# A change to a kernel

A Trainium2 kernel in Tile. Each change is traced through the code before it is run; then its result is given, and at the end why.

## The inputs

From the reference program:

~~~python
D_MODEL = 1024
BATCH = 1
SEQ = 2048
DEPTH = 1
SSM_WIDTH = 512
SSM_GROUP = 16
SSM_GROUPS = SSM_WIDTH // SSM_GROUP
SSM_STATE = 64
ATT_HEADS = 8
ATT_HEAD_DIM = 64
ATT_WIDTH = ATT_HEADS * ATT_HEAD_DIM
KV_LATENT = 128
IDX_HEADS = 4
IDX_HEAD_DIM = 64
TOPK_MAX = 256
Q_BLOCK = 128
FFN_HIDDEN = ((-(-8 * D_MODEL // 3) + 255) // 256) * 256
IN_SIZES = (SSM_WIDTH, ATT_WIDTH, KV_LATENT, IDX_HEADS * IDX_HEAD_DIM, IDX_HEAD_DIM, IDX_HEADS, D_MODEL, D_MODEL)
D_IN = sum(IN_SIZES)
EPS = 1e-6
kernel_name = "hybrid_s5_dsa_swiglu_adaln"
~~~

The reference program's inputs, by name, type and shape:

~~~text
x: float32 [1, 2048, 1024]
c: float32 [1, 1024]
w_mod: float32 [1, 1024, 6144]
b_mod: float32 [1, 6144]
norm1_g: float32 [1, 1024]
w_in: float32 [1, 1024, 3524]
ssm_a_re: float32 [1, 32, 64]
ssm_a_im: float32 [1, 32, 64]
ssm_log_dt: float32 [1, 32]
ssm_b_re: float32 [1, 32, 64, 16]
ssm_b_im: float32 [1, 32, 64, 16]
ssm_c_re: float32 [1, 32, 16, 64]
ssm_c_im: float32 [1, 32, 16, 64]
ssm_d: float32 [1, 512]
w_ssm_glu: float32 [1, 512, 2048]
b_ssm_glu: float32 [1, 2048]
kv_norm_g: float32 [1, 128]
idx_k_norm_g: float32 [1, 64]
w_uk: float32 [1, 128, 8, 64]
w_uv: float32 [1, 128, 8, 64]
w_attn_proj: float32 [1, 512, 1024]
w_out: float32 [1, 1024, 1024]
norm2_g: float32 [1, 1024]
w_ffn_gate: float32 [1, 1024, 2816]
w_ffn_up: float32 [1, 1024, 2816]
w_ffn_down: float32 [1, 2816, 1024]
final_g: float32 [1024]
~~~

## The kernel

This version passes the check below. Parts that the changes do not touch are left out, as marked.

~~~python
import math
from contextlib import ExitStack
from itertools import cycle
import concourse.bass as bass
import concourse.tile as tile
from concourse import mybir
F32 = mybir.dt.float32
F32R = mybir.dt.float32r
BF = mybir.dt.bfloat16
I32 = mybir.dt.int32
U32 = mybir.dt.uint32
AF = mybir.ActivationFunctionType
OP = mybir.AluOpType
PSUM = bass.MemoryType.PSUM
N = 2048
D = 1024
DIN = 3524
HID = 2816
EPS = 1e-6
FILL = -3.0e38
MASK = -1.0e30
NSEL = 256
O_XS, O_Q, O_CKV, O_QI, O_KI, O_GA, O_GB = 0, 512, 1024, 1152, 1408, 1476, 2500
RSSM = (0, 0.0)
KP = 1
# ... lines 26 to 40 stand in the diff
PN = 4
AGES = (2, 4)
CAP = 7.8907
FL = 3
MB = 'abc'
HN = (4, 3, 2)
TN = (3, 3, 3)
NL = (11, 7, 6, 5)
NN = (4, 7, 4, 3)
UU = 0
# ... lines 51 to 57 stand in the diff
        nc = tc.nc
        self.V, self.A, self.G, self.T, self.S = nc.vector, nc.scalar, nc.gpsimd, nc.tensor, nc.sync
        self.qT = scratch("qT", (4, 128, N), F32)
        self.cT = scratch("cT", (128, N), F32)
        self.sga = scratch("sga", (8, 128, N), F32)
        self.sgb = scratch("sgb", (8, 128, N), F32)
        self.xcd = scratch("xcd", (2, 128, 32 * 128), F32)
        self.qid = scratch("qid", (2, 128, N), F32)
        self.opd = scratch("opd", (8, 128, 4, 2, 512), F32)
        self.etd = scratch("etd", (16, 128, 2, 512), F32)
# ... lines 68 to 73 stand in the diff
        self.hp = scratch("hp", (7, HID // 256, 128, 2, 512), F32)
        self.ud = scratch("ud", (2, 128, 8, 2, 512), F32)
    def big(self, shape, name, dt=F32R):
        return self.pool.tile(shape, dt, name=name, tag="p8")
    def half(self, shape, name, dt=F32):
        return self.pool.tile(shape, dt, name=name, tag="h4")
    def qtr(self, shape, name, dt=F32):
        return self.pool.tile(shape, dt, name=name, tag="q2")
    def sm(self, shape, name, dt=F32):
        return self.pool.tile(shape, dt, name=name, tag="sm")
    def bank(self, tag, name, shape=(128, 512)):
        return self.psum.tile(list(shape), F32, name=name, tag=next(self.kinds[tag]))
    def mm(self, ps, lhsT, rhs, start, stop):
        self.T.matmul(ps, lhsT, rhs, start=start, stop=stop)
    def mm3(self, ps, ah, al, bh, bl, start, stop):
        self.mm(ps, ah, bh, start, False)
        self.mm(ps, ah, bl, False, False)
        self.mm(ps, al, bh, False, stop)
    def tr(self, out, in_):
        self.T.transpose(out, in_, self.ident)
    def lo(self, out, src, hi, eng=None):
        (eng or self.V).tensor_tensor(out, src, hi.bitcast(F32), op=OP.subtract)
    def rsqrt(self, ss, inv_n, n):
        for r in self.rsqrt_steps(ss, inv_n, n):
            pass
        return r
    def rsqrt_steps(self, ss, inv_n, n):
        V = self.V
        v = self.sm([128, n], "rs_v")
        i = self.sm([128, n], "rs_i", I32)
        r = self.sm([128, n], "rs_r")
        t = self.sm([128, n], "rs_t")
        V.tensor_scalar(v, ss, inv_n, EPS, op0=OP.mult, op1=OP.add)
        yield r
        V.tensor_scalar(i, v.bitcast(I32), 1, None, op0=OP.logical_shift_right)
        yield r
        V.tensor_scalar(r.bitcast(I32), i, -1.0, float(0x5F3759DF), op0=OP.mult, op1=OP.add)
# ... lines 111 to 118 left out
    def store(self, dst, src, delay=8.0):
        self.stores.append((self.now + delay, dst, src))
        self.stores.sort(key=lambda s: s[0])
# ... lines 122 to 124 left out
    def flush(self, t=1e9):
        while self.stores and self.stores[0][0] <= t:
            _, dst, src = self.stores.pop(0)
            self.S.dma_start(dst, src)
    def consts(self, pool):
        V, G, S, ins = self.V, self.G, self.S, self.ins
        jp = self.qtr([128, 128], "jp", I32)
        G.iota(jp, pattern=[[1, 128]], base=0, channel_multiplier=-1)
        self.shift = pool.tile([128, 240], F32, name="shift")
# ... lines 134 to 140 stand in the diff
        self.ccols = pool.tile([128, 80], F32, name="ccols")
        self.g1 = self.ccols[:, 64:72]
        self.g2 = self.ccols[:, 72:80]
        self.bm = self.ccols[:, 0:48]
# ... lines 145 to 151 stand in the diff
        self.gs1 = pool.tile([128, 8], F32, name="gs1")
        self.sh1 = pool.tile([128, 8], F32, name="sh1")
        self.gs2 = pool.tile([128, 8], F32, name="gs2")
        self.sh2 = pool.tile([128, 8], F32, name="sh2")
        self.gate1 = pool.tile([128, 8], F32, name="gate1")
        self.gate2 = pool.tile([128, 8], F32, name="gate2")
        self.R8 = pool.tile([128, 32], F32, name="R8")
# ... lines 159 to 164 stand in the diff
        for r, n, name in ((0, 48, "b_mod"), (48, 16, "b_ssm_glu"), (64, 8, "norm1_g"), (72, 8, "norm2_g")):
            S.dma_start(t[r:r + n], ins[name].rearrange("o (k p) -> (o k) p", p=128))
        S.dma_start(self.kvg, ins["kv_norm_g"].rearrange("o p -> p o"))
        for s in range(2):
            S.dma_start(self.ikg[s * 64:s * 64 + 64], ins["idx_k_norm_g"].rearrange("o p -> p o"))
        yield
        ps = self.bank("x", "cps", (128, 80))
        self.T.transpose(ps, t, self.ident[:80, :80])
        V.tensor_copy(self.ccols, ps)
        yield
    def mod_first(self):
        V, S, A = self.V, self.S, self.A
        wm = self.ins["w_mod"][0]
        ps = [self.bank(tag, "mps") for tag in ("mm", "s", "mm", "s")]
        quarters = [slice(c * 512, (c + 1) * 512) for c in range(4)]
        W = [self.big([128, 2048], "mw", F32) for _ in range(8)]
# ... lines 181 to 191 left out
        row = self.big([128, 2048], "mrow", F32)
        pc = self.bank("x", "mpc")
        for x in [(acc, self.ones)] + [(W[k], self.cond[:, k:k + 1]) for k in range(MD, 6)]:
            for q, cs in enumerate(quarters):
                self.mm(ps[q][:1], x[1], x[0][:, cs], x[0] is acc, False)
        for q, cs in enumerate(quarters):
            for k in (6, 7):
                self.mm(ps[q][:1], self.cond[:, k:k + 1], W[k][:, cs], False, k == 7)
            with self.tc.high_priority(200):
                (V.tensor_copy if q % 2 else A.copy)(row[:1, cs], ps[q][:1])
                for j in range(4 * q, 4 * q + 4):
                    self.T.transpose(pc[:, j:j + 1], row[:1, j * 128:(j + 1) * 128], self.ident[:1, :1])
# ... lines 204 to 208 left out
    def mod_acc(self, c0, n):
        V, S = self.V, self.S
        wm = self.ins["w_mod"][0]
        tile = self.half if n == 1024 else self.big
# ... lines 213 to 218 left out
        nxt = [load(0), load(1)]
        for k in range(8):
            nxt.append(load(k + 2))
            if n == 1024:
                yield 2
            wt = nxt.pop(0)
# ... lines 225 to 230 left out
    def mod_cols(self, acc, o, n, bcol, tag):
        ps = self.bank(tag, "mps")
        for j in range(n):
            self.mm(ps[:, j:j + 1], acc[:, o + j * 128:o + (j + 1) * 128], self.ones[:, 0:1], True, True)
# ... lines 235 to 237 left out
    def row(self, out, cols, tag):
        for c in range(2):
            ps = self.bank(tag, "rps")
# ... lines 241 to 255 left out
    def row_norm(self, i):
# ... lines 257 to 260 left out
        ss = self.sm([128, 2], "ss")
# ... lines 262 to 272 left out
        ps = self.bank(tag, "xps", (128, 2, 256))
# ... lines 274 to 277 left out
    def alloc_u(self, c, n8):
        U, P = [], []
# ... lines 280 to 305 left out
    def build_u(self, i, c, n8, gs, sh, tag, ahead):
        V, A, G = self.V, self.A, self.G
        self.alloc_u(c, n8)
        U = self.U[c]
        for x in range(2):
            cs = slice(x * 256, (x + 1) * 256)
            more = x == 0 or ahead
# ... lines 313 to 362 left out
    def proj(self, W, c, evac, beside=()):
        it = iter(beside)
        ps = self.bank("mm", "pps")
        U = self.U[c]
# ... lines 367 to 391 left out
    def main_A(self, order, n8, eng):
# ... lines 393 to 396 left out
        todo = [[(hf, kind, j, o) for kind in kinds for j, o in enumerate(cols[kind])] for hf, kinds in order]
        flat = [t[3] for seg in todo for t in seg]
# ... lines 399 to 403 left out
        w.append(self.wsplit(raws.pop(0), eng))
        yield None
        def weights(i):
            raws.append(raw(i + 2))
            r = raws.pop(0)
            with self.tc.high_priority(UW):
                w.append(self.wsplit(r, eng) if r is not None else None)
            return w.pop(0)
# ... lines 412 to 414 left out
        for x, seg in enumerate(todo):
            n = len(seg)
            last = x + 1 == len(todo)
            first, then = self.load_u(1, 0) if x == 2 else build(x, 1, 0, False), ()
# ... lines 419 to 421 left out
            W = {}
            for y, (i, c) in enumerate(seq):
                left = len(seq) - y
                if left == TN[x] and not last:
                    then = self.load_u(0, n8) if x else build(1, 0, n8, True)
                if y == 2 * HN[x]:
                    self.seg = x
                if i not in W:
                    W[i] = weights(done + i)
                hf, kind, j, _ = seg[i]
                for t in self.proj(W[i], c, lambda c, ps: getattr(self, "ev_" + kind)(hf, j, c, ps),
                                   first if y < HN[x] else then):
# ... lines 434 to 448 left out
        while self.queue:
            self.run_later()
    def ev_kiwi(self, hf, j, c, ps):
        V, A = self.V, self.A
        t0 = hf * 1024 + c * 512
        if t0 == 0:
            self.K1 = self.big([128, N], "K1")
            self.K2 = self.big([128, N], "K2")
        raw = self.qtr([128, 512], "kraw")
        A.copy(raw, ps)
        def first():
# ... lines 460 to 466 stand in the diff
                A.activation(kn[:, t, 0], pt[:, t, :64], AF.Square, accum_out=ss[:, t:t + 1])
            rs = self.rsqrt(ss, 1.0 / 64, 4)
            for t in range(4):
                for s in range(2):
                    V.tensor_scalar(kn[:, t, s], pt[:, t, :64], rs[:, t:t + 1], None, op0=OP.mult)
            def second():
                pk = self.bank("x", "kpk")
                for t in range(4):
                    self.tr(pk[:, t * 128:(t + 1) * 128], kn[:, t].rearrange("p s d -> p (s d)"))
                k1, k2 = self.K1[:, t0:t0 + 512], self.K2[:, t0:t0 + 512]
                A.activation(k1, pk, AF.Copy, scale=self.ikg[:, 0:1])
                V.scalar_tensor_tensor(k2, pk, self.ikg[:, 0:1], k1.bitcast(F32), op0=OP.mult, op1=OP.subtract)
            self.later(2, second)
        self.later(1, first)
    def ev_qi(self, hf, j, c, ps):
        t0 = hf * 1024 + c * 512
        o = self.qtr([128, 512], "qio")
        self.A.copy(o, ps)
        self.A.dma_start(self.qid[j, :, t0:t0 + 512], o)
        if j == 1 and c == 1:
            self.later(2, lambda: setattr(self, "ready", hf + 1))
    def ev_xs(self, hf, j, c, ps):
        A, V = self.A, self.V
# ... lines 490 to 495 left out
        def chunks():
            xc = self.half([128, 8, 8, 16], "xc")
            xv = xsT.rearrange("p (c i) -> p i c", i=8)
            for b in range(2):
                pt = self.bank("x", "xcp", (128, 4, 128))
                for r in range(4):
                    self.tr(pt[:, r], xv[:, 7 - (4 * b + r)])
                V.tensor_copy(xc[:, :, 4 * b:4 * b + 4, :].rearrange("p g r c -> p r g c"),
                              pt.rearrange("p r (g c) -> p r g c", c=16))
            self.store(self.xcd[hf, :, j * 1024:(j + 1) * 1024], xc.rearrange("p g r c -> p (g r c)"))
        self.later(1, chunks)
    def split_q(self, qe, qo, ps, scale):
        V, A = self.V, self.A
        lo, hi = slice(0, 64), slice(64, 128)
        A.activation(qe[lo], ps[lo], AF.Copy, scale=scale)
        A.activation(qo[hi], ps[hi], AF.Copy, scale=scale)
        V.scalar_tensor_tensor(qe[hi], ps[lo], scale, qe[lo].bitcast(F32), op0=OP.mult, op1=OP.subtract)
        V.scalar_tensor_tensor(qo[lo], ps[hi], scale, qo[hi].bitcast(F32), op0=OP.mult, op1=OP.subtract)
    def ev_ckv(self, hf, j, c, ps):
        V, A = self.V, self.A
        t0 = hf * 1024 + c * 512
        raw = self.qtr([128, 512], "craw")
        A.copy(raw, ps)
        def first():
            pt = self.bank("x", "cpt", (128, 4, 128))
            for t in range(4):
                self.tr(pt[:, t], raw[:, t * 128:(t + 1) * 128])
            ss = self.sm([128, 4], "css")
            cn = self.qtr([128, 4, 128], "cn")
            for t in range(4):
                A.activation(cn[:, t], pt[:, t], AF.Square, accum_out=ss[:, t:t + 1])
            rs = self.rsqrt(ss, 1.0 / 128, 4)
            for t in range(4):
                V.tensor_scalar(cn[:, t], pt[:, t], rs[:, t:t + 1], None, op0=OP.mult)
            def second():
                pk = self.bank("x", "cpk")
                for t in range(4):
                    self.tr(pk[:, t * 128:(t + 1) * 128], cn[:, t])
                co = self.qtr([128, 512], "co")
                A.activation(co, pk, AF.Copy, scale=self.kvg[:, 0:1])
                A.dma_start(self.cT[:, t0:t0 + 512], co)
            self.later(2, second)
        self.later(1, first)
    def ev_q(self, hf, j, c, ps):
        t0 = hf * 1024 + c * 512
        o = self.qtr([128, 512], "qo")
        self.A.activation(o, ps, AF.Copy, scale=0.125)
        self.A.dma_start(self.qT[j, :, t0:t0 + 512], o)
    def ev_g(self, dst, hf, j, c, ps):
        t0 = hf * 1024 + c * 512
        o = self.qtr([128, 512], "go")
        self.A.activation(o, ps, AF.Sigmoid)
        self.A.dma_start(dst[j, :, t0:t0 + 512], o)
# ... lines 549 to 552 left out
    def select0(self):
        V = self.V
        cm = self.qtr([128, 256], "cmb", BF)
        V.memset(cm[:, :128], 0.0)
        V.tensor_scalar(cm[:, 128:], self.causal, 0.0, MASK, op0=OP.is_lt, op1=OP.mult)
        self.S.dma_start(self.md[0], cm[:, 128:])
        self.S.dma_start(self.md[1], cm)
    def index_load(self, b):
        raw = self.qtr([128, 2, 128], "qraw")
        self.S.dma_start(raw, self.qid[:, :, b * 128:(b + 1) * 128].rearrange("m p t -> p m t"))
        self.qpre[b] = raw
    def index_split(self, b):
        raw = self.qpre[b]
# ... lines 566 to 572 stand in the diff
            self.index_load(b)
            yield 2.5
            self.index_split(b)
        q = self.qpre.pop(b)
        if then is not None:
            self.index_load(then)
        SC = self.half([128, 1024], "SC") if W <= 1024 else self.big([128, 2048], "SC", F32)
        lag = None
        for k0 in range(0, W, 512):
            n = min(512, W - k0)
            for h in range(4):
                ps = self.bank("s", "sps")
                self.mm(ps[:, :n], q[:, h], self.K1[:, k0:k0 + n], True, False)
                self.mm(ps[:, :n], q[:, h], self.K2[:, k0:k0 + n], False, True)
                r = self.qtr([128, 512], "rl")[:, :n]
# ... lines 588 to 742 stand in the diff
        natn = iter(range(16))
        def nat(name):
            i = next(natn)
            return natp[i // 8][:, i % 8]
        are, aim = nat("are"), nat("aim")
        ldt = self.sm([32, 1], "ldt")
# ... lines 749 to 751 left out
        dt = self.sm([32, 1], "dt")
        A.activation(dt, ldt, AF.Exp)
        mag = nat("mag")
        A.activation(mag, are, AF.Exp, scale=dt[:, 0:1])
# ... lines 756 to 760 left out
        V.tensor_scalar(n, n, magic, None, op0=OP.add)
        V.tensor_scalar(n, n, magic, None, op0=OP.subtract)
# ... lines 763 to 767 left out
        A.activation(hs, ang, AF.Sin, scale=0.5)
        V.tensor_tensor(cs, hs, hs, op=OP.mult)
# ... lines 770 to 773 left out
        V.tensor_tensor(lre, mag, cs, op=OP.mult)
        V.tensor_tensor(lim, mag, sn, op=OP.mult)
        den, t1, l1 = nat("den"), nat("t1"), nat("l1")
        V.tensor_tensor(den, are, are, op=OP.mult)
        V.tensor_tensor(t1, aim, aim, op=OP.mult)
        V.tensor_tensor(den, den, t1, op=OP.add)
        V.reciprocal(den, den)
        V.tensor_scalar(l1, lre, -1.0, None, op0=OP.add)
        V.tensor_tensor(cre, l1, are, op=OP.mult)
        V.tensor_tensor(t1, lim, aim, op=OP.mult)
        V.tensor_tensor(cre, cre, t1, op=OP.add)
        V.tensor_tensor(cre, cre, den, op=OP.mult)
        V.tensor_tensor(cim, lim, are, op=OP.mult)
        V.tensor_tensor(t1, l1, aim, op=OP.mult)
        V.tensor_tensor(cim, cim, t1, op=OP.subtract)
        V.tensor_tensor(cim, cim, den, op=OP.mult)
        V.tensor_copy(src[:, :, 64:], src[:, :, :64])
        src2 = self.qtr([32, 3, 128], "psrc2")
        for i, x in enumerate((cs, sn, mag)):
# ... lines 793 to 795 left out
        ps = self.bank("x", "prp", (128, 16, 32))
        for i in range(4):
            self.T.transpose(ps[:, i], src[:, i], self.ident[:32, :32])
        for i in range(3):
            self.T.transpose(ps[:, 4 + i], src2[:, i], self.ident[:32, :32])
        P = self.qtr([128, 7, 32], "ssmP")
        V.tensor_copy(P, ps[:, :7])
        yield 3
        sg = self.sm([128, 1], "sg")
# ... lines 805 to 810 left out
        V.tensor_copy(self.PR[:, 1], P[:, 0])
        V.tensor_copy(self.PI[:, 1], P[:, 1])
# ... lines 813 to 834 left out
        F = self.qtr([128, 8, 2, 32], "ssmF")
# ... lines 836 to 842 left out
        self.E16 = self.big([128, 4, 32, 16], "E16", F32)
# ... lines 844 to 893 left out
    def ssm_ops(self):
        V, A, G, S = self.V, self.A, self.G, self.S
# ... lines 896 to 914 left out
        W = inputs(0)
        yield 3.3
        for bt in range(8):
# ... lines 918 to 929 left out
            W = None
# ... lines 931 to 933 left out
            pt = self.bank("s", "Tps", (128, 8, 4, 16))
            for i in range(8):
                self.mm(pt[:, i], self.shift[:, i * 16:i * 16 + 128], nst, True, True)
            tf = self.qtr([128, 4, 128], "Tf")
# ... lines 938 to 941 left out
            if bt < 7:
                W = inputs(bt + 1)
# ... lines 944 to 948 left out
        G, S = self.G, self.S
# ... lines 950 to 966 left out
        self.E16 = None
        yield from self.ssm_ops()
    def main_ssm(self):
        V, A, G, S = self.V, self.A, self.G, self.S
# ... lines 971 to 1015 left out
        def u_rot(p):
            pu = ups.pop(p)
            Z = zs[p] = self.half([128, 2, 2, 256], "sZ")
# ... lines 1019 to 1021 left out
        def scan(p):
# ... lines 1023 to 1028 left out
            P = Ps[p] = self.half([128, 2, 2, 256], "sP")
# ... lines 1030 to 1032 left out
        def p_split(p):
            P = Ps.pop(p)
# ... lines 1035 to 1037 left out
        def y_mm(p):
            yps[p] = py = self.bank("mm", "syp", (128, 2, 256))
            x, ph = xhl.pop(p), phl.pop(p)
            for g in range(2):
                T = op[p // 2, 0][:, :, 2 * (p % 2) + g]
# ... lines 1043 to 1091 left out
    def main_glu(self):
        V, A, G, S = self.V, self.A, self.G, self.S
# ... lines 1094 to 1125 left out
        for hf in range(2):
            for j in range(8):
                wn = self.wsplit(r) if r is not None else None
                r = raw(hf * 8 + j + 2)
                for t in range(2):
                    cs = slice(t * 512, (t + 1) * 512)
                    ts = slice(hf * 1024 + t * 512, hf * 1024 + (t + 1) * 512)
# ... lines 1133 to 1135 left out
                    for s, ps in ((1, pg), (0, pv)):
                        ss = slice(s * 128, (s + 1) * 128)
# ... lines 1138 to 1156 left out
        V = self.V
# ... lines 1158 to 1172 left out
    def att_init(self):
        V, A, G, S, ins = self.V, self.A, self.G, self.S, self.ins
# ... lines 1175 to 1181 left out
        self.C = [self.big([128, N], "C") for _ in range(2)]
        for t in range(4):
            ts = slice(t * 512, (t + 1) * 512)
# ... lines 1185 to 1189 left out
    def att_masks(self):
        mask = {}
        for a in range(7, 16):
# ... lines 1193 to 1195 left out
            for b in pack:
                W = (b + 1) * 128
# ... lines 1198 to 1202 left out
    def attention(self, tail, then):
        V, A, G, S, ins = self.V, self.A, self.G, self.S, self.ins
        C, UK, UV, mask = self.C, self.UK, self.UV, {}
        keys, vals = {}, {}
        first = True
        def prep_v(p):
            Vt = [[self.half([128, 8, 128], "Vt", F32R) for _ in range(2)] for _ in range(2)]
            for t in range(4):
# ... lines 1211 to 1220 left out
                for e in range(2):
                    v = Vt[e][t // 2][:, 4 * (t % 2):4 * (t % 2) + 4]
                    hi = v[:, :, e * 64:e * 64 + 64]
# ... lines 1224 to 1229 left out
        def prep_k(h):
            K = [[self.half([128, 1024], "K", F32R) for _ in range(2)] for _ in range(2)]
            Q = self.big([128, N], "Qh")
# ... lines 1233 to 1237 left out
            for t in range(4):
                ts = slice(t * 512, (t + 1) * 512)
# ... lines 1240 to 1264 left out
        def scores():
            for i in range(128):
                h, b = divmod(i, 16)
                W = (b + 1) * 128
                first, end = group(b)
# ... lines 1270 to 1274 left out
                P = pages[h, end][:, o:o + W]
# ... lines 1276 to 1279 left out
                sm = self.sm([128, 2], "sum")
# ... lines 1281 to 1321 left out
        def value(u, kp):
            h, m = units[u]
            P = (Ps[2 * u], Ps[2 * u + 1])
# ... lines 1325 to 1347 left out
            def product():
# ... lines 1349 to 1355 left out
                if kt == last:
                    del outs[u]
                    def store():
                        e = h % 2
                        a, b = slice(e * 64, e * 64 + 64), slice(64 - e * 64, 128 - e * 64)
                        ot = self.qtr([128, 2, 256], "ot")
                        A.copy(ot[a, 1], po[b])
                        A.copy(ot[a, 0], po[a])
                        G.tensor_tensor(ot[a, 0], ot[a, 0], ot[a, 1], op=OP.add)
                        S.dma_start(self.od[h // 2, a, m * 256:(m + 1) * 256], ot[a, 0])
# ... lines 1366 to 1373 left out
        def low():
# ... lines 1375 to 1386 left out
        first = False
        sc = scores()
# ... lines 1389 to 1391 left out
        for u, (h, m) in enumerate(units):
            if m == 0:
                nxt = chain(h + 1) if h < 7 else tail()
# ... lines 1395 to 1414 left out
        while lows or prods:
            low = list(lows)
# ... lines 1417 to 1471 left out
    def load_g(self, e, j):
        if j == 8:
            e, j = e + 1, 0
        if e < 8:
            ts = slice(e * 256, (e + 1) * 256)
# ... lines 1477 to 1483 left out
    def merge(self):
        V, A, G, S, ins = self.V, self.A, self.G, self.S, self.ins
        WO, AP_ = self.WO, self.AP_
        def project(e):
            o = self.osp.pop(e)
            M = [[self.half([128, 4, 256], "M", F32R) for _ in range(2)] for _ in range(2)]
# ... lines 1490 to 1539 left out
        rest = (x for w in self.wo for x in w)
# ... lines 1541 to 1556 left out
    def ffn_input(self, e, xs):
        V, A, G = self.V, self.A, self.G
        ss = self.sm([128, 2], "fss")
# ... lines 1560 to 1575 left out
        for k in range(4):
# ... lines 1577 to 1585 left out
            T = self.qtr([128, 4, 128], "ut")
# ... lines 1587 to 1622 left out
        V, G, A = self.V, self.G, self.A
# ... lines 1624 to 1633 left out
                V.tensor_tensor(x, A12, R[w, "S"][:, 1], op=OP.subtract)
# ... lines 1635 to 1640 left out
    def ffn_up(self):
        V, A, G = self.V, self.A, self.G
        np_ = HID // 256
        seq = [(hf, j, p, w) for hf in range(2) for j in range(np_) for p in range(7) for w in range(2)]
        self.X, self.xr, parts = {}, {}, {}
        C, T, Z, M, H = {}, {}, {}, {}, {}
# ... lines 1647 to 1694 left out
        L = FL
# ... lines 1696 to 1725 left out
        self.X = None
# ... lines 1727 to 1729 left out
    def ffn_down(self):
        V, A, G, S, ins = self.V, self.A, self.G, self.S, self.ins
# ... lines 1732 to 1739 left out
        raws, parts, acc, T2 = {}, {}, {}, {}
        ss = self.qtr([128, 16, 2], "fss")
# ... lines 1742 to 1853 left out
        for n, (p, j) in enumerate(seq):
# ... lines 1855 to 1862 left out
            for x, (hf, i) in enumerate(pairs):
                ts = slice(i * 128, (i + 1) * 128)
# ... lines 1865 to 1869 left out
        for hf in range(2):
# ... lines 1871 to 1873 left out
            def split_a(hf, j):
                As.append(split_b(rawa.pop((hf, j))))
            for j in range(nj):
                if hf == 0:
                    if j + 3 < nj:
                        rawb[j + 3], rawa[0, j + 3] = last_b(j + 3), last_a(0, j + 3)
                    B.append(split_b(rawb.pop(j)))
                else:
                    rawa.setdefault((1, j), None)
                if rawa.get((hf, j)) is None:
                    rawa[hf, j] = last_a(hf, j)
                split_a(hf, j)
                if hf == 0:
                    for i in range(4):
                        ts = slice(i * 128, (i + 1) * 128)
                        self.mm3(ps[i], As[j][:, 0, ts], As[j][:, 1, ts], B[j][:, 0], B[j][:, 1], j == 0, j == nj - 1)
# ... lines 1890 to 1897 left out
            else:
                for i in range(4):
                    ts = slice(i * 128, (i + 1) * 128)
                    o = self.psum.tile([128, 512], F32, name="dps", tag="bbca"[i])
                    for j in range(nj):
                        self.mm3(o, As[j][:, 0, ts], As[j][:, 1, ts], B[j][:, 0], B[j][:, 1], j == 0, j == nj - 1)
# ... lines 1904 to 1912 left out
    def beside(self, main, *bgs):
        for t in main:
            self.now += t
            self.flush(self.now)
            for b in bgs:
                if b[0] is not None:
                    b[2] = min(b[2] + t * b[1], CAP)
            while True:
                b = max((b for b in bgs if b[0] is not None and b[2] > 0), key=lambda b: b[2], default=None)
                if b is None:
                    break
# ... lines 1924 to 1926 left out
                elif x is None:
# ... lines 1928 to 1931 left out
    def drain(self, *bgs):
        live = [b for b in bgs if b[0] is not None]
        while live:
# ... lines 1935 to 1943 left out
        self.flush()
    def run(self, stop=99):
        tc = self.tc
        self.stores, self.now, self.qpre, self.left, self.xsT = [], 0.0, {}, 99, {}
# ... lines 1948 to 1954 stand in the diff
            self.U, self.Up = {}, {}
            first, rest = ("kiwi", "qi", "xs"), ("ckv", "q", "ga", "gb")
            order = ((0, first), (1, first + rest), (0, rest))
            self.rows(self.ins["x"][0], [hf for hf, _ in order[:2]])
# ... lines 1959 to 1976 left out
                next(mod, None)
                self.early_U(early, 3)
            for _ in self.row_norm(2):
                pass
# ... lines 1981 to 1992 stand in the diff
                yield from self.att_init()
                for t in att:
                    if t is None:
                        break
# ... lines 1997 to 2003 stand in the diff
                    yield t
            att = self.attention(self.merge_weights, self.merge_first)
            build = [ssm_build, BR, 0.0]
            sel = [[select(g), r, 0.0] for g, r in zip(GROUPS, SR)]
# ... lines 2008 to 2010 left out
            def lead():
                while self.left > LEAD[0] or build[0] is not None:
# ... lines 2013 to 2016 left out
            md = [self.mod_rest(), MR, 0.0]
            self.beside(main, build, *sel, ld)
            self.drain(build)
            for b, r in zip(sel, RSSM):
                b[1] = r
            self.beside(ssm, *sel)
            for b, r in zip(sel, RGLU):
                b[1] = r
            self.beside(self.glu, *sel, md, hd)
            self.drain(*sel, md, hd)
# ... lines 2027 to 2029 left out
            self.banks(mm=MB)
# ... lines 2031 to 2033 left out
class Tagged:
    def __init__(self, pool, sizes):
        self.pool, self.sizes = pool, sizes
    def tile(self, shape, dt, name, tag):
        return self.pool.tile(shape, dt, name=name, tag=tag, bufs=self.sizes[tag])
# ... lines 2039 to 2041 left out
def kernel(**inputs):
    import numpy as np
    import concourse.bacc as bacc
    from concourse.bass_utils import run_bass_kernel_spmd
    nc = bacc.Bacc("TRN2", target_bir_lowering=False, num_devices=1)
    arrays, aps = {}, {}
    for name in _INS:
        a = np.ascontiguousarray(inputs[name])
        arrays[f"in_{name}_dram"] = a
        aps[name] = nc.dram_tensor(f"in_{name}_dram", a.shape, mybir.dt.from_np(a.dtype), kind="ExternalInput").ap()
    out = nc.dram_tensor("out_0_dram", (1, N, D), F32, kind="ExternalOutput").ap()
    def scratch(name, shape, dt):
        return nc.dram_tensor(f"scratch_{name}", list(shape), dt, kind="Internal").ap()
    with tile.TileContext(nc, schedule_with_timeline_sim=True) as tc:
        Kernel(tc, aps, out, scratch).run()
    r = run_bass_kernel_spmd(nc, [arrays], core_ids=[0])
    return r.results[0]["out_0_dram"]
~~~

## The check

Each version is built for the chip and then run in the instruction-level simulator with its race detector on. The run must end, and the outputs must be finite and agree with the reference within bounds. A version can fail by a data race, a semaphore race, a deadlock, NaN or inf, wrong values, a read of memory that it has not written, or a refusal by the build. The simulator fills memory that was never written with NaN and refuses most reads of bytes that still belong to an earlier tile. Tile gives a tile its slot at its first write; tiles of one tag take their slots in the order in which the code first writes them, while other ready work may be reordered; a deadlock over slots is found when the kernel is built.

## Change 1, to the kernel above

~~~diff
--- before.py
+++ after.py
@@ -26,15 +26,15 @@
 PF = 0.0
 PRE = 3
 MD = 6
-C16 = 0.0011
-CM = (0.0018, 0.0012, 0.0018)
-CLO = 0.00162
-CJ = 0.00146
-CTD = 0.000575
 CTA = 0.000664
 CIX = 0.825
+CFIN = (0.0028, 0.0012, 0.0008)
 BR = 0.6
-SR = (0.8, 0.75)
+SR = (0.55, 0.55)
+SCALE = 2.0 ** 70
+FAR = 2.0 ** 26
+AIM = 252.0
+DECAY = 0.7
 HR = 0.4882
 MR = 0.6383
 LEAD = (14, 10, 6)
@@ -51,7 +51,7 @@
 UW = 148
 UQ = 209
 RGLU = (0.396, 0.6)
-GROUPS = ((((7, 6), ()), ((15,), ()), ((13,), ())), (((), (5, 4, 3, 2)), ((), (14, 12, 10)), ((), (11, 9, 8))))
+GROUPS = ((((7, 6), 11), ((15,), 11), ((13,), 11)), (((5, 4, 3, 2), 14), ((14, 12, 10), 11), ((11, 9, 8), 11)))
 class Kernel:
     def __init__(self, tc, ins, out, scratch):
         self.tc, self.nc, self.ins, self.out = tc, tc.nc, ins, out
@@ -68,6 +68,7 @@
         self.yd = scratch("yd", (4, 128, N), F32)
         self.md = [scratch(f"md{b}", (128, (b + 1) * 128), BF) for b in range(16)]
         self.msd = scratch("msd", (8, 128, N), F32)
+        self.scd = [scratch(f"scd{b}", (128, (b + 1) * 128), F32) for b in range(16)]
         self.od = scratch("od", (4, 128, N), F32)
         self.hd = scratch("hd", (N, D), F32)
         self.xpd = scratch("xpd", (8, 2, 128, 4, 512), F32)
@@ -134,7 +135,7 @@
         V.memset(self.shift[:, :112], 0.0)
         self.ident = self.shift[:, 112:]
         V.tensor_scalar(self.ident, jp, 0.0, None, op0=OP.is_equal)
-        self.causal = pool.tile([128, 128], F32, name="causal")
+        self.causal = pool.tile([128, 128], BF, name="causal")
         V.tensor_scalar(self.causal, jp, 0.0, FILL, op0=OP.is_gt, op1=OP.mult)
         self.ones = pool.tile([128, 1], F32, name="ones")
         V.memset(self.ones, 1.0)
@@ -145,7 +146,7 @@
         self.kvg = pool.tile([128, 1], F32, name="kvg")
         self.ikg = pool.tile([128, 1], F32, name="ikg")
         self.bglu = self.ccols[:, 48:64]
-        cc = pool.tile([128, 8], F32, name="cc")
+        cc = self.qtr([128, 8], "cc")
         S.dma_start(cc, ins["c"].rearrange("o (k p) -> p (o k)", p=128))
         self.cond = pool.tile([128, 8], F32, name="cond")
         self.A.activation(self.cond, cc, AF.Silu)
@@ -159,6 +160,13 @@
         self.dcol = pool.tile([128, 32], F32, name="dcol")
         self.J = pool.tile([128, 128], F32, name="J")
         self.WI = pool.tile([128, 16, 4], F32, name="WI")
+        ni = self.qtr([128, 24], "ni", I32)
+        G.iota(ni[:, :16], pattern=[[128, 16]], base=1, channel_multiplier=1)
+        G.iota(ni[:, 16:], pattern=[[1, 8]], base=1, channel_multiplier=0)
+        self.NV = pool.tile([128, 24], F32, name="NV")
+        V.tensor_copy(self.NV, ni)
+        self.found = pool.tile([128, 16], F32, name="found")
+        V.memset(self.found[:, :2], 256.0)
     def consts_load(self):
         S, V, ins = self.S, self.V, self.ins
         t = self.qtr([80, 128], "crows")
@@ -460,7 +468,7 @@
             pt = self.bank("x", "kpt", (128, 4, 128))
             for t in range(4):
                 self.tr(pt[:, t], raw[:, t * 128:(t + 1) * 128])
-            V.tensor_scalar(self.WI[:, t0 // 128:t0 // 128 + 4, :], pt[:, :, 64:68], 0.0625, None, op0=OP.mult)
+            V.tensor_scalar(self.WI[:, t0 // 128:t0 // 128 + 4, :], pt[:, :, 64:68], 0.0625 * SCALE, None, op0=OP.mult)
             ss = self.sm([128, 4], "kss")
             kn = self.qtr([128, 4, 2, 64], "kn")
             for t in range(4):
@@ -566,7 +574,13 @@
         self.qpre[b] = q = self.qtr([128, 4, 128], "Qg", F32R)
         for m in range(2):
             self.split_q(q[:, 2 * m], q[:, 2 * m + 1], raw[:, m], 1.0)
-    def index_scores(self, b, then):
+    def index_ranks(self):
+        self.rank = self.half([128, N], "rank", mybir.dt.int16)
+        for k0 in range(0, N, 512):
+            t = self.qtr([128, 512], "ranki", I32)
+            self.G.iota(t, pattern=[[-1, 512]], base=-1 - k0, channel_multiplier=0)
+            self.V.tensor_copy(self.rank[:, k0:k0 + 512], t)
+    def index_scores(self, b, then, junk, ss):
         V, A = self.V, self.A
         W = (b + 1) * 128
         if b not in self.qpre:
@@ -588,155 +602,155 @@
                 A.activation(r, ps[:, :n], AF.Relu)
                 if lag:
                     lag()
-                def lag(sc=SC[:, k0:k0 + n], r=r, h=h):
-                    wi = self.WI[:, b, h:h + 1]
-                    if h == 0:
-                        V.tensor_scalar(sc, r, wi, 0.0, op0=OP.mult, op1=OP.add)
-                    else:
-                        V.scalar_tensor_tensor(sc, r, wi, sc, op0=OP.mult, op1=OP.add)
+                def lag(sc=SC[:, k0:k0 + n], r=r, h=h, more=self.rank[:, k0:k0 + n]):
+                    V.scalar_tensor_tensor(sc, r, self.WI[:, b, h:h + 1], sc if h else more, op0=OP.mult, op1=OP.add)
                 if then is not None and k0 + 512 >= W and h == (1 if W > 512 else 2):
                     self.index_split(then)
                 yield CIX * n / 512 + 0.1
         lag()
+        A.activation(junk[:, :W], SC[:, :W], AF.Square, scale=1.0 / SCALE, accum_out=ss)
         d = SC[:, W - 128:W]
         V.tensor_tensor(d, d, self.causal, op=OP.add)
+        self.store(self.scd[b], SC[:, :W], 4.0)
         return SC[:, :W]
-    def masks(self, b, s, th):
-        V, G = self.V, self.G
+    def select_group(self, bs, passes, then):
+        V, A = self.V, self.A
+        nb = len(bs)
+        W_ = [(b + 1) * 128 for b in bs]
+        sm = self.pool.tile([128, 16, nb], F32, name="tsel", tag="ts")
+        L, H, T = sm[:, 0:3], sm[:, 3:6], sm[:, 6:9]
+        C, KW, e, x, far = (sm[:, i] for i in range(9, 14))
+        smu = sm.bitcast(U32)
+        UP, DN, Q = smu[:, 14:15], smu[:, 15:16], sm[:, 14:16]
+        junk = self.qtr([128, 2048], "ja", mybir.dt.int8)
+        S_ = []
+        for i, (b, nxt) in enumerate(zip(bs, bs[1:] + (None,))):
+            S_.append((yield from self.index_scores(b, nxt, junk, C[:, i:i + 1])))
+        V.memset(H[:, 1:], -AIM)
+        V.memset(T[:, 0:1], 0.0)
+        V.memset(far, 2049.0)
+        for i, b in enumerate(bs):
+            V.memset(KW[:, i:i + 1], W_[i] / 2 - AIM)
+            V.tensor_scalar(Q[:, 0, i:i + 1], self.NV[:, b:b + 1], -float(NSEL - 1), None, op0=OP.add)
+            V.tensor_scalar(L[:, 1:, i], self.NV[:, b:b + 1].to_broadcast([128, 2]), -AIM, None, op0=OP.add)
+        V.reciprocal(Q[:, 0], Q[:, 0])
+        V.tensor_tensor(Q[:, 0], C, Q[:, 0], op=OP.mult)
+        V.tensor_scalar(Q[:, 1], C, 1.0 / AIM, None, op0=OP.mult)
+        Qi = Q.bitcast(I32)
+        V.tensor_scalar(Qi, Qi, 1, None, op0=OP.logical_shift_right)
+        V.tensor_scalar(Qi, Qi, 1.0, float(0x1FBD1DF5), op0=OP.mult, op1=OP.add)
+        V.tensor_scalar(L[:, 0], Q[:, 0], 1.15 * SCALE, None, op0=OP.mult)
+        V.tensor_scalar(H[:, 0], Q[:, 1], -1.15 * SCALE, None, op0=OP.mult)
+        wide = lambda y, n: y.to_broadcast([128, n, nb])
+        for p in range(passes):
+            for i in range(nb):
+                A.activation(junk[:, :W_[i]], S_[i], AF.Sign, bias=T[:, 0, i:i + 1], accum_out=C[:, i:i + 1])
+            yield sum(W_) * CTA + 0.1 * nb + 0.8
+            V.scalar_tensor_tensor(T[:, 1:], wide(sm[:, 9:10], 2), 0.5, wide(sm[:, 10:11], 2), op0=OP.mult, op1=OP.add)
+            V.tensor_scalar(UP, T[:, 1:2], 0.0, None, op0=OP.is_ge)
+            V.tensor_scalar(DN, T[:, 1:2], 0.0, None, op0=OP.is_lt)
+            w2 = sm[:, 2:6:3]
+            V.tensor_scalar(w2, w2, DECAY, None, op0=OP.mult)
+            V.copy_predicated(L, wide(UP, 3), T)
+            V.copy_predicated(H, wide(DN, 3), T)
+            if p + 1 < passes:
+                V.tensor_tensor(x, L[:, 2], H[:, 2], op=OP.subtract)
+                V.tensor_tensor(e, H[:, 0], L[:, 0], op=OP.subtract)
+                V.reciprocal(x, x)
+                V.tensor_tensor(e, e, L[:, 2], op=OP.mult)
+                V.tensor_tensor(e, e, x, op=OP.mult)
+                V.tensor_tensor(T[:, 0], L[:, 0], e, op=OP.add)
+                if p == 0:
+                    V.copy_predicated(T[:, 0], DN[:, 0], far)
+            yield 0.5
+        V.tensor_copy(T[:, :2], H[:, :2])
+        V.tensor_scalar(UP, L[:, 1:2], 4.0, None, op0=OP.is_le)
+        V.copy_predicated(T[:, :2], wide(UP, 2), L[:, :2])
+        V.tensor_scalar(far, T[:, 0], -FAR, None, op0=OP.mult)
+        if then is not None:
+            self.index_load(then)
+        m8 = self.qtr([128, nb + 4, 8], "m8")
+        for i in range(nb):
+            W = W_[i]
+            n = -(-W // 512)
+            for c in range(n):
+                s = S_[i][:, c * 512:min((c + 1) * 512, W)]
+                y = self.qtr([128, 512], "near")[:, :s.shape[1]]
+                A.activation(y, s, AF.Identity, bias=far[:, i:i + 1], scale=-FAR)
+                V.tensor_tensor(y, s, y, op=OP.min)
+                V.max(m8[:, nb + c if n > 1 else i], y)
+            if n > 1:
+                V.max(m8[:, i], m8[:, nb:nb + n])
+            yield W * CFIN[0]
+        z = m8[:, nb:2 * nb]
+        dX = T[:, 1].unsqueeze(2).to_broadcast([128, nb, 8])
+        V.tensor_tensor(z, self.NV[:, 16:].unsqueeze(1).to_broadcast([128, nb, 8]), dX, op=OP.add)
+        V.tensor_scalar(z, z, -3.75, None, op0=OP.add)
+        V.tensor_tensor(z, z, z, op=OP.mult)
+        V.scalar_tensor_tensor(z, z, 0.25, m8[:, :nb], op0=OP.is_lt, op1=OP.mult)
+        V.tensor_reduce(e, z, axis=mybir.AxisListType.X, op=OP.add)
+        V.scalar_tensor_tensor(x, T[:, 1], 3.75, T[:, 0], op0=OP.is_ge, op1=OP.mult)
+        V.tensor_tensor(e, e, x, op=OP.subtract)
+        for i, b in enumerate(bs):
+            W = W_[i]
+            gt = self.half([128, 2048], "gt", BF)[:, :W]
+            V.tensor_scalar(gt, S_[i], e[:, i:i + 1], None, op0=OP.is_ge, op1=OP.add, accum_out=self.found[:, b:b + 1])
+            yield W * CFIN[1]
+            A.activation(gt, gt, AF.Copy, scale=-MASK, bias=MASK)
+            self.store(self.md[b], gt, 8.0)
+            if i == nb - 1 and then is not None:
+                self.index_split(then)
+            yield W * CFIN[2]
+            S_[i] = None
+    def check_found(self):
+        V, tc = self.V, self.tc
+        t = self.qtr([128, 16], "fnd")
+        V.tensor_scalar(t, self.found, -float(NSEL), None, op0=OP.add)
+        V.tensor_tensor(t, t, t, op=OP.mult)
+        s = self.sm([128, 1], "fnds")
+        V.tensor_reduce(s, t, axis=mybir.AxisListType.X, op=OP.add)
+        ps = self.bank("x", "fps", (1, 1))
+        self.mm(ps, s, self.ones, True, True)
+        bad = self.sm([1, 1], "bad", I32)
+        V.tensor_scalar(bad, ps, 0.5, None, op0=OP.is_ge)
+        v = self.nc.values_load(bad, engines=[mybir.EngineType.DVE, mybir.EngineType.SP], min_val=0, max_val=1)
+        tiles = [self.big([128, 2048], "SC", F32), self.qtr([128, 6], "ex")]
+        tiles += [self.half([128, 2048], n, BF) for n in ("gt", "eq", "rk")]
+        with tc.If(v > 0):
+            for b in range(2, 16):
+                self.exact(b, *tiles)
+        for t in tiles:
+            V.memset(t[:, :1], 0.0)
+    def exact(self, b, s, sm, *rest):
+        V, S = self.V, self.S
         W = (b + 1) * 128
-        gt, eq = (self.half([128, 2048], n, BF)[:, :W] for n in ("gt", "eq"))
-        need = self.sm([128, 1], "need")
+        s, gt, eq, rk = (x[:, :W] for x in (s, *rest))
+        S.dma_start(s, self.scd[b])
+        C, need = sm[:, 0:1], sm[:, 1:2]
+        K, X, T, P = (sm.bitcast(U32)[:, i:i + 1] for i in range(2, 6))
+        th = sm[:, 4:5]
+        def count(t):
+            V.tensor_scalar(gt, s, t, None, op0=OP.is_ge, op1=OP.add, accum_out=C)
+        count(0.0)
+        V.tensor_scalar(P, C, NSEL - 0.5, None, op0=OP.is_lt)
+        V.tensor_scalar(P, P, 31, None, op0=OP.logical_shift_left)
+        V.tensor_scalar(X.bitcast(I32), P.bitcast(I32), 31, None, op0=OP.arith_shift_right)
+        V.memset(need, 0.0)
+        V.tensor_copy(K.bitcast(F32), need)
+        for bit in range(30, -1, -1):
+            V.scalar_tensor_tensor(T, K, 1 << bit, X, op0=OP.bitwise_or, op1=OP.bitwise_xor)
+            count(th)
+            V.tensor_scalar(P, C, NSEL - 0.5, float(1 << bit), op0=OP.is_ge, op1=OP.mult)
+            V.tensor_tensor(K, K, P, op=OP.bitwise_or)
+        V.tensor_tensor(T, K, X, op=OP.bitwise_xor)
         V.tensor_scalar(gt, s, th, None, op0=OP.is_gt, op1=OP.add, accum_out=need)
         V.tensor_scalar(eq, s, th, None, op0=OP.is_equal)
-        yield W * CM[0]
         V.tensor_scalar(need, need, -float(NSEL), None, op0=OP.add)
-        rk = self.half([128, 2048], "rk", BF)[:, :W]
         V.tensor_tensor_scan(rk, self.ones[:, 0:1].to_broadcast([128, W]), eq, need, op0=OP.mult, op1=OP.add)
-        yield W * CM[1]
         V.scalar_tensor_tensor(eq, rk, 0.0, eq, op0=OP.is_le, op1=OP.mult)
         V.tensor_tensor(gt, gt, eq, op=OP.add)
-        mk = rk
-        G.tensor_scalar(mk, gt, -MASK, MASK, op0=OP.mult, op1=OP.add)
-        self.store(self.md[b], mk, 16.0)
-        yield W * CM[2]
-    def select_group(self, ab, db, then):
-        V, A = self.V, self.A
-        U16 = mybir.dt.uint16
-        na, nd = len(ab), len(db)
-        nb = na + nd
-        S_, W_ = [], [(b + 1) * 128 for b in ab + db]
-        for b, nxt in zip(ab + db, (ab + db)[1:] + (None,)):
-            S_.append((yield from self.index_scores(b, nxt)))
-        def tile16(W, name, dt=BF):
-            return (self.half([128, 2048], name, dt) if W > 1024 else self.qtr([128, 1024], name, dt))[:, :W]
-        I16 = mybir.dt.int16
-        hi, low = [], []
-        for i in range(na, nb):
-            h = tile16(W_[i], "hi16", I16)
-            x = S_[i].bitcast(I16).rearrange("p (w t) -> p w t", t=2)[:, :, 1]
-            V.tensor_scalar(h, x, 0.0, 32767.0, op0=OP.is_lt, op1=OP.mult)
-            V.tensor_tensor(h, x, h, op=OP.bitwise_xor)
-            hi.append(h)
-            yield W_[i] * C16
-        sm = self.pool.tile([128, 8, nb], U32, name="tsel", tag="ts")
-        K, X, T, P, T2, KN, KL = (sm[:, i] for i in range(7))
-        C = sm.bitcast(F32)[:, 7]
-        Tf = T.bitcast(F32)
-        F = self.pool.tile([128, 2 * nb], F32, name="tf", tag="tf")
-        LM, KF = F[:, :na], F[:, nb + na:]
-        a, d = slice(0, na), slice(na, nb)
-        for i in range(na):
-            V.memset(LM[:, i:i + 1], 510.5 - W_[i])
-        ts = max(sum(W_[na:]) * CTD + 0.6, sum(W_[:na]) * CTA + 0.1 * na + 1.0 if na else 0)
-        junk = [self.qtr([128, 2048], "ja", mybir.dt.int8) if na else None, None]
-        if nd:
-            junk[1] = tile16(max(W_[na:]), "junk")
-            V.memset(KF, 0.0)
-        if na:
-            V.memset(Tf[:, a], 0.0)
-        def narrow(bit):
-            def first():
-                V.tensor_scalar(K[:, a], P[:, a], 31, None, op0=OP.logical_shift_left)
-                V.tensor_scalar(X[:, a].bitcast(I32), K[:, a].bitcast(I32), 31, None, op0=OP.arith_shift_right)
-            return [lambda: V.tensor_tensor(P[:, a], C[:, a], LM, op=OP.is_ge),
-                    first if bit == 31 else lambda: V.scalar_tensor_tensor(
-                        K[:, a], P[:, a], bit, K[:, a], op0=OP.logical_shift_left, op1=OP.bitwise_or),
-                    lambda: V.tensor_scalar(X[:, a], X[:, a], 0x7FFFFFFF, 0x7FFFFFFF, op0=OP.bitwise_and,
-                                            op1=OP.bitwise_xor) if bit == 31 else None,
-                    lambda: V.scalar_tensor_tensor(T[:, a], K[:, a], 1 << (bit - 1), X[:, a], op0=OP.bitwise_or,
-                                                   op1=OP.bitwise_xor) if bit else None]
-        for it in range(33):
-            bit = 15 - (it - 1) % 16
-            if nd and it:
-                V.tensor_scalar(C[:, d], C[:, d], 255.5, float(1 << bit), op0=OP.is_ge, op1=OP.mult)
-                V.scalar_tensor_tensor(KF, C[:, d], -float(1 << bit) / (2 if bit else 1), KF, op0=OP.add, op1=OP.add)
-            if nd and it == 16:
-                V.tensor_scalar(P[:, d], KF, 32768.0, None, op0=OP.add)
-                V.tensor_scalar(K[:, d], P[:, d], 16, None, op0=OP.logical_shift_left)
-                V.tensor_scalar(X[:, d].bitcast(I32), K[:, d].bitcast(I32), 31, None, op0=OP.arith_shift_right)
-                V.tensor_scalar(X[:, d], X[:, d], 0x7FFFFFFF, 0xFFFFFFFF, op0=OP.bitwise_and, op1=OP.bitwise_xor)
-                V.tensor_tensor(T[:, d], K[:, d], X[:, d], op=OP.bitwise_xor)
-                V.scalar_tensor_tensor(T2[:, d], K[:, d], 0xFFFF, X[:, d], op0=OP.bitwise_or, op1=OP.bitwise_xor)
-                for i in range(na, nb):
-                    W = W_[i]
-                    lw = tile16(W, "lo16", U16)
-                    for k0 in range(0, W, 512):
-                        k1 = min(k0 + 512, W)
-                        c = self.qtr([128, 512], "clamp")[:, :k1 - k0]
-                        V.tensor_scalar(c, S_[i][:, k0:k1], Tf[:, i:i + 1], T2.bitcast(F32)[:, i:i + 1], op0=OP.max,
-                                        op1=OP.min)
-                        V.tensor_tensor(lw[:, k0:k1], c.bitcast(U16).rearrange("p (w t) -> p w t", t=2)[:, :, 0],
-                                        X[:, i:i + 1].bitcast(U16)[:, 0:1].to_broadcast([128, k1 - k0]),
-                                        op=OP.bitwise_xor)
-                    low.append(lw)
-                    hi[i - na] = None
-                    yield W * CLO
-                V.memset(KF, 32768.0)
-            steps = narrow(32 - it) if na and it else []
-            if it == 32:
-                for f in steps:
-                    f()
-                break
-            for i in range(nd):
-                V.tensor_scalar(junk[1][:, :W_[na + i]], (low or hi)[i], KF[:, i:i + 1], None, op0=OP.is_ge, op1=OP.add,
-                                accum_out=C[:, na + i:na + i + 1])
-                if steps:
-                    steps.pop(0)()
-            for f in steps:
-                f()
-            if na:
-                yield 1.2
-            for i in range(na):
-                A.activation(junk[0][:, :W_[i]], S_[i], AF.Sign, bias=Tf[:, i:i + 1], accum_out=C[:, i:i + 1])
-            yield ts
-        if nd:
-            V.tensor_copy(P[:, d], KF)
-            V.tensor_tensor(K[:, d], K[:, d], P[:, d], op=OP.bitwise_or)
-        if na:
-            V.tensor_scalar(X[:, a], X[:, a], 0x80000000, None, op0=OP.bitwise_xor)
-            V.tensor_scalar(KL[:, a], K[:, a], 0xFFFF, None, op0=OP.bitwise_and)
-            V.tensor_scalar(KL[:, a], KL[:, a], 1.0, None, op0=OP.add)
-            V.tensor_scalar(KN[:, a], K[:, a], 16, None, op0=OP.logical_shift_right)
-            V.tensor_scalar(T[:, a], KL[:, a], 16, None, op0=OP.logical_shift_right)
-            V.tensor_tensor(KN[:, a], KN[:, a], T[:, a], op=OP.add)
-            V.tensor_scalar(KL[:, a], KL[:, a], 0xFFFF, None, op0=OP.bitwise_and)
-            V.scalar_tensor_tensor(KN[:, a], KN[:, a], 16, KL[:, a], op0=OP.logical_shift_left, op1=OP.bitwise_or)
-            V.tensor_tensor(T[:, a], KN[:, a], X[:, a], op=OP.bitwise_xor)
-            for i in range(na):
-                jv = tile16(W_[i], "jv")
-                V.tensor_scalar(jv, S_[i], Tf[:, i:i + 1], None, op0=OP.is_ge, op1=OP.add, accum_out=C[:, i:i + 1])
-                yield W_[i] * CJ + 0.5
-            V.tensor_scalar(P[:, a], C[:, a], 255.5, None, op0=OP.is_ge)
-            V.copy_predicated(K[:, a], P[:, a], KN[:, a])
-        V.tensor_tensor(T, K, X, op=OP.bitwise_xor)
-        if then is not None:
-            self.index_load(then)
-        for i, b in enumerate(ab + db):
-            for x, t in enumerate(self.masks(b, S_[i], Tf[:, i:i + 1])):
-                yield t
-                if i == nb - 1 and x == 1 and then is not None:
-                    self.index_split(then)
-            S_[i] = None
+        V.tensor_scalar(rk, gt, -MASK, MASK, op0=OP.mult, op1=OP.add)
+        S.dma_start(self.md[b], rk)
     def ssm_prep(self):
         V, A, G, S, ins = self.V, self.A, self.G, self.S, self.ins
         natp = [self.qtr([32, 8, 64], "natp") for _ in range(2)]
@@ -1948,7 +1962,7 @@
         with ExitStack() as st:
             cp = st.enter_context(tc.tile_pool(name="consts", bufs=1))
             wp = st.enter_context(tc.tile_pool(name="work", bufs=1))
-            self.pool = Tagged(wp, dict(p8=9, h4=27, q2=12, sm=12, ts=2, tf=2))
+            self.pool = Tagged(wp, dict(p8=9, h4=27, q2=12, sm=12, ts=2))
             self.psum = Tagged(st.enter_context(tc.tile_pool(name="ps", bufs=1, space=PSUM)), dict(a=3, b=3, c=2))
             self.banks(mm="a", s="b", x="c", u="ab")
             self.consts(cp)
@@ -1981,12 +1995,15 @@
             next(ssm_build)
             early = None
             self.ready = self.seg = 0
+            self.rank = None
             self.E16 = self.second = False
             def select(groups):
-                for g, (ab, db) in enumerate(groups):
-                    while self.seg < 1 or max(ab + db) >= 8 and (self.ready < 2 or self.E16 is not None):
+                for g, (bs, passes) in enumerate(groups):
+                    while self.seg < 1 or max(bs) >= 8 and (self.ready < 2 or self.E16 is not None):
                         yield None
-                    yield from self.select_group(ab, db, (groups[g + 1][0] + groups[g + 1][1])[0] if g + 1 < len(groups) else None)
+                    if self.rank is None:
+                        self.index_ranks()
+                    yield from self.select_group(bs, passes, groups[g + 1][0][0] if g + 1 < len(groups) else None)
             def head():
                 while not self.second:
                     yield None
@@ -1997,7 +2014,9 @@
                     yield t
                 while any(g[0] is not None for g in sel):
                     yield None
+                self.rank = None
                 self.flush()
+                self.check_found()
                 for t in att:
                     if t is None:
                         break
~~~

### Trace

1. The diff by hunk.
 - Constants: `CFIN`, `SCALE = 2**70`, `FAR = 2**26`, `AIM`, `DECAY` arrive.
 - `GROUPS` now holds (blocks, passes).
 - New DRAM scratch `scd[b]`.
 - `causal` becomes BF, and `cc` moves to tag q2.
 - `NV` [128,24] and `found` [128,16] join the consts pool.
 - `WI` is multiplied by `SCALE`.
 - `index_ranks` makes an int16 `rank` in one h4 slot.
 - `index_scores` seeds with `rank`, sums squares into `ss`, and stores to `scd`.
 - `select_group` is rewritten as an interpolating search with a top-8 finish. `check_found` and `exact` are a fallback under `tc.If`.
 - Tag `tf` is gone, and `select` and the attention start are rewired.

2. Space. 9·8192 + 27·4096 + 12·2048 = 208896 bytes, against about 208 KiB, which leaves about 3,900 for consts, sm and ts. Consts change by -256 (`causal`), -32 (`cc`), +96 (`NV`) and +64 (`found`), giving -128. `ts` goes from 2·8·4·4 = 256 to 2·16·4·4 = 512, so +256. Removing `tf` gives at least -64. The net is about +64 bytes. Left-out allocations keep the complete total from being formed; this growth is small.

3. First reads of `sm`. L is fully written: L[0] from Q[0], L[1:] from `NV` minus `AIM`. H[0] comes from Q[1], and H[1:] is memset. T[0] is memset, and T[1:] is computed each pass before any copy. C is written by `accum_out=ss` for each i, KW and `far` by memset, and Q[0] and Q[1] before the shift. `e` and `x` are written before they are read. UP and DN reuse Q's bytes after its last use. No byte of `sm` is read unwritten.

4. Is the count arithmetic right? T[0] is the negated threshold. Sign sums to pos - neg, so 0.5·C + W/2 - 252 equals count - 252. For b=7, W=1024 and KW=260; a sum of -512 gives 4, which means count 256. `sm[:, 2:6:3]` picks rows 2 and 5, the weights of L and H. UP requires ≥ 0 and DN < 0, so L[2] ≥ 0 and H[2] < 0. H[2] shrinks at worst to 252·0.7^14, about 1.7, so `V.reciprocal(x, x)` never meets zero. `Q[:, 0]` divides by n - 255, and b=2, row 0 gives 257 - 255 = 2.

5. Ties. Zero scores become -1-k from `rank`, within int16 to -2048. Ordinary nonzero scores, scaled by 2^70, swallow it. When pass 0 finds fewer than 252 positives, `far` sets T to 2049, below every rank value. Lower index ranks higher, the order the old scan gave.

6. The finish. With X = count - 252, the wanted rank below the threshold is j = 4 - X, and (j + X - 3.75)² = 0.0625 passes `is_lt` 0.25. X=4 takes T[0] through `is_ge` 3.75. H may lie more than 8 away and then no j matches; `found` differs from 256 and the fallback catches it. `m8` has nb+4 rows. For b=15, nb=1 and n=4 it writes rows 1 to 4 of 5. For nb=4, W=768 writes rows 4 and 5 of 8, and z = rows 4 to 7 is written by `tensor_tensor` before it is read.

7. Can the near key overflow? A masked column holds about -3.0e38, and `A.activation(y, s, AF.Identity, bias=far..., scale=-FAR)` gives about 2e46, beyond fp32, so y is +inf there on ordinary fp32 arithmetic. The next line, `V.tensor_tensor(y, s, y, op=OP.min)`, returns s, finite. No inf·0 follows, since `m8` is built after the min. Columns above the threshold stay finite. The inf is therefore real but transient; the printed kernel does not show whether the run inspects intermediates. This remains the sharpest risk.

8. The key's precision: just above threshold t, s differs by at least about 2^-24·t, so (t-s)·2^26 is at most about -4t, below any wanted value. Just below, the product is at least about 4t, so the min gives s. The Trainium skill states the affine is one fused multiply-add with a single rounding, so no cancellation is lost.

9. Operand legality. Immediates and [128,1] pointers suit the DVE and ACT instructions. `rank` as int16 is a second stream converted on load. `copy_predicated` has uint32 masks. The Square output in int8 `junk` is discarded, though its conversion can exceed int8; the sum is taken from fp32 results. G does iota in SBUF only. The check reads PSUM from V. bf16 `causal` holds -3e38 within range, and `select0` only tests its sign.

10. Are all `found` columns written? The groups cover 7,6,15,13 and 5,4,3,2,14,12,10,11,9,8, hence all of 2 to 15; columns 0 and 1 are memset to 256. `check_found` runs after every `sel` has ended and after `self.flush()`, so each `scd[b]` and `md[b]` store is issued before `exact` names those tensors. Tile tracks the DRAM dependences.

11. Slots. `rank` holds one h4 slot until its last read in `index_scores`, while `hi16` and `lo16` are gone, and `eq` and `rk` are left only in `check_found`. Big SC tiles: at most three from group (14,12,10) or (11,9,8) plus one from (15) or (13), as before. In q2, `junk`, a pending `qraw`, `m8` and rotating `near` come to fewer than `clamp`, `hi16`, `junk` and `lo16` held. `gt` is released once its deferred store, flushed when due, has completed, and `beside` flushes at every main step. No slot cycle shows.

12. The conditional. `values_load` names DVE and SP, and `exact` uses only V and `S.dma_start`. The tiles are first written inside the block, and `V.memset(t[:, :1], 0.0)` touches each afterwards on either branch; nothing outside the block reads them. Inside, `X`, `K`, `P`, `T` are written before use: `count(0.0)` writes C, then P, X, `need`, K. Reading `bad` follows its write by tracked dependence. Builder behaviour for slots first written within `If` is not settled by the printed lines.

13. Weighing. No wrong count, unwritten read or unordered access was found. The candidates are the transient +inf of step 7, certain to arise but consumed by min, and then the build of the `If`. The riskiest new access is y over masked columns, closed for values by `V.tensor_tensor(y, s, y, op=OP.min)`. The forecast is a pass, with E as the main alternative.

Verdict before the run: it passes the check (chance of passing: 62 in 100).

### Result

The version produced NaN or inf.

~~~text
NonfiniteError: dt.float32@SC_2024_set+512:[[1024, 128], [1, 512]]_scaled_and_biased has 8128 nonfinite elements, 12.40234375%
~~~

## Trying a fix

Step 7 found this +inf: `scaled_and_biased` is the near key before `OP.min`, and 8128 = 128·127/2 counts the diagonal block's masked elements. The fill needs a magnitude below about 5e30 yet far beyond any score; `MASK` in `causal` supplies both and leaves `FAR` alone.

~~~diff
--- before.py
+++ after.py
@@ -137,5 +137,5 @@
         V.tensor_scalar(self.ident, jp, 0.0, None, op0=OP.is_equal)
         self.causal = pool.tile([128, 128], BF, name="causal")
-        V.tensor_scalar(self.causal, jp, 0.0, FILL, op0=OP.is_gt, op1=OP.mult)
+        V.tensor_scalar(self.causal, jp, 0.0, MASK, op0=OP.is_gt, op1=OP.mult)
         self.ones = pool.tile([128, 1], F32, name="ones")
         V.memset(self.ones, 1.0)
~~~

A masked column now holds about -1e30, and 2^26 times that is 6.7e37, finite in fp32; the threshold term is far smaller. Scores near 1e21 to 1e22, if that is their size, stay far above the fill, `OP.min` still returns the fill, and `select0` tests only a sign. No space or slot changes. The remaining risk is a fault this stop hid, chiefly in `check_found` with tiles first written inside `tc.If`. Chance of passing: 77 in 100.

The patched version passed the check.

The run confirms that the finite fill is enough, though the patched version was not run on a chip. The patch cures the fault: the near key itself is now finite, and the search, the top-8 finish and the fallback stay. It gives up only the size of the fill. "Scores near 1e21 to 1e22" and the threshold term rest on data not printed, and that no left-out line needs the larger fill in `causal` rests on the pass alone. The pass does not show that the body of `tc.If` ran.

## Why change 1 failed

An activation's scaled and biased value that overflows fails even if a later instruction discards it: the rule comes from the check, which lists NaN or inf, and from the message, which stops at the activation's scaled and biased value. Before the change no printed line multiplied a score that held the fill.

On a chip, `min` would probably restore the finite score, so likely only the checker objects. The Trainium skill says that infinities of the scaled input go to per-function constants.

The trace in hindsight. Step 7 found the place, the operand and the magnitude, then let them go: "The inf is therefore real but transient; the printed kernel does not show whether the run inspects intermediates." The kernel did not have to show that, since the check lists NaN or inf among the ways a version fails.

Step 13 repeated the error. It called the inf "certain to arise but consumed by min" and still ranked a pass first, although a certain event should have decided the forecast.

Step 11's comparison of q2 demand is wrong for the groups (14,12,10) and (11,9,8): with `W > 1024` the old `tile16` took h4 for `hi16`, `junk` and `lo16`, so of the four tiles named only `clamp` was in q2, while the new code takes `junk`, `m8` and `near` there. This failure does not turn on it; the patched version, with the same tiles, was built and passed.

Step 8's bound takes `t` as positive. For a negative threshold a wanted score can lie below the key of a column just above it; a wrong pick would then have to be caught by `found`.

Step 4's bound of about 1.7 on the shrunken `H[2]` is also wrong: `copy_predicated` can put a small value such as -1 there, and `DECAY` shrinks it further in later passes. It still stays below zero while `L[2]` is not negative, so the conclusion about `V.reciprocal(x, x)` holds.

To carry over. When a change multiplies data that still holds a mask fill, compute fill times scale plus bias against the fp32 limit. Where the check forbids non-finite values on the way, a later `min` does not excuse an overflow.
